# A change to a kernel

A Trainium2 kernel in raw Bass. Each change is traced through the code before it is run; then its result is given, and at the end why.

## The inputs

From the reference program:

~~~python
D_MODEL = 2048
BATCH = 1
SEQ = 512
DEPTH = 2
DEC_BATCH = 8
DEC_SEQ = 1
PAST_LEN = 4096
PAGE_SIZE = 128
HEAD_DIM = 128
H_HG = 4
H_ML = 6
H_RT = 6
W_HG = H_HG * HEAD_DIM
W_ML = H_ML * HEAD_DIM
W_RT = H_RT * HEAD_DIM
D_MIX = W_HG + W_ML + W_RT
CONV_W = 4
HG_CHUNK = 16
CHUNK = 64
ROPE_BASE = 10000.0
EPS = 1e-6
COL_SIZES = (W_HG, W_HG, W_HG,
             W_ML, W_ML, W_ML, H_ML, H_ML,
             W_RT, W_RT, W_RT,
             D_MIX)
N_IN = sum(COL_SIZES)
kernel_name = 'hymba_hgrn2_mlstm_retnet_step'
_drawn_inputs = setup_inputs
def setup_inputs(seed: int = 0) -> dict:
    key = jax.random.key(seed)
    ks = jax.random.split(key, 24)
    def nrm(k, shape, s):
        return s * jax.random.normal(k, shape, dtype=jnp.float32)
    return {
        'x_prompt': nrm(ks[0], (BATCH, SEQ, D_MODEL), 1.0),
        'x_sample': nrm(ks[1], (DEC_BATCH, DEC_SEQ, D_MODEL), 1.0),
        'state_hgrn': nrm(ks[2], (DEPTH, DEC_BATCH, H_HG, HEAD_DIM, HEAD_DIM), 0.5),
        'state_mlstm_C': nrm(ks[3], (DEPTH, DEC_BATCH, H_ML, HEAD_DIM, HEAD_DIM), 0.5),
        'state_mlstm_n': nrm(ks[4], (DEPTH, DEC_BATCH, H_ML, HEAD_DIM), 0.5),
        'state_mlstm_m': nrm(ks[5], (DEPTH, DEC_BATCH, H_ML), 1.0),
        'state_mlstm_conv': nrm(ks[6], (DEPTH, DEC_BATCH, CONV_W - 1, 2 * W_ML), 1.0),
        'state_ret': nrm(ks[7], (DEPTH, DEC_BATCH, H_RT, HEAD_DIM, HEAD_DIM), 0.5),
        'c_prompt': nrm(ks[8], (BATCH, D_MODEL), 1.0),
        'c_sample': nrm(ks[9], (DEC_BATCH, D_MODEL), 1.0),
        'g_norm': 1.0 + nrm(ks[10], (DEPTH, D_MODEL), 0.02),
        'w_ada': nrm(ks[11], (DEPTH, D_MODEL, 3 * D_MODEL), 0.5 * D_MODEL ** -0.5),
        'b_ada': nrm(ks[12], (DEPTH, 3 * D_MODEL), 0.02),
        'w_in': nrm(ks[13], (DEPTH, D_MODEL, N_IN), D_MODEL ** -0.5),
        'hgrn_lb': nrm(ks[14], (DEPTH, W_HG), 1.0),
        'mlstm_conv_w': nrm(ks[15], (DEPTH, CONV_W, 2 * W_ML), CONV_W ** -0.5),
        'mlstm_conv_b': nrm(ks[16], (DEPTH, 2 * W_ML), 0.02),
        'mlstm_b_i': nrm(ks[17], (DEPTH, H_ML), 0.1),
        'mlstm_b_f': jnp.linspace(3.0, 6.0, H_ML, dtype=jnp.float32)[None, :] + nrm(ks[18], (DEPTH, H_ML), 0.1),
        'mlstm_skip': 1.0 + nrm(ks[19], (DEPTH, W_ML), 0.02),
        'w_gn': 1.0 + nrm(ks[20], (DEPTH, D_MIX), 0.02),
        'w_out': nrm(ks[21], (DEPTH, D_MIX, D_MODEL), D_MIX ** -0.5),
        'g_final': 1.0 + nrm(ks[22], (D_MODEL,), 0.02),
    }
def setup_inputs(seed=0):
    import zlib
    import numpy as np
    out = dict(_drawn_inputs(seed))
    spreads = {}
    factors = {'mlstm_skip': 8.0, 'w_gn': 8.0, 'g_final': 2.826}
    for name, (base, spread) in spreads.items():
        noise = np.random.default_rng([zlib.crc32(name.encode()), seed]).standard_normal(out[name].shape)
        drawn = base * np.exp(spread * noise) if base else spread * noise
        out[name] = __import__('jax').numpy.asarray(drawn.astype(out[name].dtype))
    for name, factor in factors.items():
        out[name] = (out[name] * factor).astype(out[name].dtype)
    return out
~~~

## The kernel

This version passes the check below. Parts that the changes do not touch are left out, as marked.

~~~python
from contextlib import ExitStack
import numpy as np
import concourse.bass as bass
from concourse import mybir
F32 = mybir.dt.float32
F32R = mybir.dt.float32r
U8 = mybir.dt.uint8
ALU = mybir.AluOpType
ACT = mybir.ActivationFunctionType
P = 128
DEPTH, D, T, NS, HD = 2, 2048, 512, 8, 128
KB = D // P
TOK = T + NS
HALF = TOK // 2
CH = 128
NC = T // CH
H_HG, H_ML, H_RT = 4, 6, 6
NH = H_HG + H_ML + H_RT
W_HG, W_ML, W_RT = H_HG * HD, H_ML * HD, H_RT * HD
# ... lines 20 to 29 left out
LEVELS = 7
# ... lines 31 to 37 left out
LOW_CUT = 4
# ... lines 39 to 43 left out
N_PRM = R_LB + DEPTH * H_HG
N_BIAS = 3 * KB + KB
# ... lines 46 to 55 stand in the diff
    i = np.arange(128)
    c = np.zeros((128, N_CST), f)
    c[:, C_ID:C_ID + 128] = np.eye(128)
    for m in range(64):
        c[m + 64, C_ROT + m] = -1.0
        c[m, C_ROT + m + 64] = 1.0
    c[:, C_NEG:C_NEG + 128] = np.where(i[None, :] >= i[:, None], 0.0, -1e30)
    lm = np.zeros((128, LEVELS * 128), f)
    for v in range(LEVELS):
        h = 64 >> v
        same = i[:, None] // (2 * h) == i[None, :] // (2 * h)
        lm[:, 128 * v:128 * v + 128] = same & (i[:, None] // h % 2 == 0) & (i[None, :] // h % 2 == 1)
    inv = (f(10000.0) ** (-np.arange(64, dtype=f) / f(64))).astype(f)
    pos = np.concatenate([np.arange(T, dtype=f), np.full(NS, PAST, f)])
    ang = (pos[None, :] * inv[:, None]).astype(f)
    ang = np.concatenate([ang, ang], 0)
    for j in range(4):
# ... lines 73 to 78 stand in the diff
        hc[h, :, HC_D:HC_D + 128] = np.where(i[None, :] >= i[:, None], np.exp(lg * np.maximum(i[None, :] - i[:, None], 0)), 0)
        hc[h, :, HC_IN:HC_IN + T] = np.exp(lg * (np.arange(T) % CH + 1.0))[None, :]
# ... lines 81 to 94 stand in the diff
            return ctx.enter_context(nc.sbuf_tensor(name, list(shape), dt))
        def sem(name):
            return ctx.enter_context(nc.semaphore(name))
        pj = ctx.enter_context(nc.psum_tensor("pj", [P, 4, 512], F32))
        mx = ctx.enter_context(nc.psum_tensor("mx", [P, 4, 512], F32))
        cst = sb("cst", P, N_CST)
# ... lines 101 to 112 left out
        t1, t2, t3, t4 = (sb(n, P, TOK) for n in ("t1", "t2", "t3", "t4"))
        lev = sb("lev", P, LEVELS, T)
# ... lines 115 to 117 left out
        kt = t2[:, 0:T].rearrange("p (c t) -> p c t", c=NC)
        vt = v[:, 0:NC * (HD + 1)].rearrange("p (c t) -> p c t", c=NC)
        ho = k[:, 0:T].rearrange("p (c t) -> p c t", c=NC)
        st = sb("st", P, NC, HD + 1)
        ss = sb("ss", P, NS, HD)
        ct = sb("ct", P, HD)
        big = lev[:, 4:6, :].rearrange("p a b -> p (a b)")
# ... lines 125 to 137 stand in the diff
        rstd = sb("rstd", P, NC + 1)
        prm = sb("prm", P, N_PRM)
# ... lines 140 to 144 left out
        mod = sb("mod", P, 3 * KB, 9)
# ... lines 146 to 154 stand in the diff
        m6 = sb("m6", H_ML, NS)
        hos = sw
        y_kept = nc.dram_tensor("y_kept", [DEPTH, P, KB * TOK], F32, kind="Internal").ap()
        def y_tile(n):
# ... lines 159 to 164 stand in the diff
        ada_in = [sem(f"ada_in{j}") for j in range(RAW)]
        ada_used = sem("ada_used")
        adb_in = [sem(f"adb_in{j}") for j in range(ADA_SLOTS)]
        raw_in = [sem(f"raw_in{j}") for j in range(2)]
        hi_done, lo_done = sem("hi_done"), sem("lo_done")
        tile_done = sem("tile_done")
        y_saved = sem("y_saved")
        y_in = [sem(f"y_in{j}") for j in range(4)]
        o_hi, o_lo = sem("o_hi"), sem("o_lo")
        xt_ready, xt_taken = sem("xt_ready"), sem("xt_taken")
        silu_c, sct_ready, sct_taken = sem("silu_c"), sem("sct_ready"), sem("sct_taken")
        init_done, c_exp, lb_diff, lb_ln = sem("init_done"), sem("c_exp"), sem("lb_diff"), sem("lb_ln")
        prm_tr, prm_taken = sem("prm_tr"), sem("prm_taken")
        ada_taken, ada_sum, mod_ready = sem("ada_taken"), sem("ada_sum"), sem("mod_ready")
        ms_ready, rs_made = sem("ms_ready"), sem("rs_made")
        sq_ready, sq_used, rs_ready = sem("sq_ready"), sem("sq_used"), sem("rs_ready")
        h_hi, hn_ready, h_ready, hs_ready = sem("h_hi"), sem("hn_ready"), sem("h_ready"), sem("hs_ready")
# ... lines 182 to 188 stand in the diff
        as_ = {n: sem("a_" + n) for n in ("vt", "kt", "sr", "l1", "l2", "kk", "eb", "lev", "cvc",
                                          "cvo", "dt", "lg", "silu", "lgz", "z", "ct", "rs")}
        gsem = {n: sem("g_" + n) for n in ("proj", "a1", "v1", "a2", "tr", "col", "v2")}
        state_in, aux_in, stored = sem("state_in"), sem("aux_in"), sem("stored")
        fin_n, fin_t, fin_e, out_st = sem("fin_n"), sem("fin_t"), sem("fin_e"), sem("out_st")
# ... lines 194 to 219 left out
        def _(e):
# ... lines 221 to 232 left out
            for l in range(DEPTH):
# ... lines 234 to 281 left out
                for which, (count, base, kind, cols) in enumerate(GROUPS):
# ... lines 283 to 289 left out
                    def head(i, n0, nxt):
                        src, dst = state[kind]
# ... lines 292 to 296 left out
                        e.wait_ge(stored, (i * per + n0) * 16)
# ... lines 298 to 300 left out
                        e.dma_start(ss[:], src[l, :, bass.ds(i, 1)].rearrange("b h k v -> k (b h) v")).then_inc(state_in, 16)
                        if kind == "rt":
                            if isinstance(i, int) and i == 0:
# ... lines 304 to 314 stand in the diff
                            e.wait_ge(as_["cvo"], n + 1)
                            held(e)
                            for j in range(2):
                                cs = bass.ds(i * HD + j * W_ML, HD)
                                e.dma_start(conv_p[l, 0, :, cs], cvo[0:PAD, j, :]).then_inc(stored, 16)
                                e.dma_start(conv_s[l, :, PAD - 1, cs], cvo[PAD:PAD + NS, j, :]).then_inc(stored, 16)
                        e.wait_ge(vs["ss"], g + 1)
                        held(e)
                        e.dma_start(dst[l, :, bass.ds(i, 1)].rearrange("b h k v -> k (b h) v"), ss[:]).then_inc(stored, 16)
# ... lines 324 to 330 stand in the diff
                            held(e)
                            e.dma_start(c_p[l, 0, bass.ds(i, 1)].rearrange("h v k -> (h v) k"), ct[:]).then_inc(stored, 16)
                        else:
                            e.wait_ge(vs["chain"], g + 1)
                            held(e)
                            out = hg_p if kind == "hg" else rt_p
                            e.dma_start(out[l, 0, bass.ds(i, 1)].rearrange("h k v -> (h k) v"),
                                        st[:, NC - 1, 0:HD]).then_inc(stored, 16)
# ... lines 339 to 381 left out
        def _(e):
            def low(t, par):
                e.wait_ge(hi_done, t + 1)
                w = raw[:, 2 * par:2 * par + 2, :].rearrange("p a b -> p (a b)")
                for c in range(LOW_CUT):
                    cs = slice(c * KB * P // LOW_CUT, (c + 1) * KB * P // LOW_CUT)
# ... lines 388 to 403 left out
        def _(e):
            def quarter(par, part, ready=None, l=0):
# ... lines 406 to 412 left out
                                            start=(kb == 0 and m == 0), stop=(kb == KB - 1 and m == 2))
# ... lines 414 to 419 stand in the diff
                last = tr(mx[:, 2, kb * 9:kb * 9 + 9], crow[:, kb * P:(kb + 1) * P], 9)
# ... lines 421 to 440 left out
            for l in range(DEPTH):
# ... lines 442 to 501 left out
                for count, base, kind, _cols in GROUPS:
                    if kind == "ml":
# ... lines 504 to 514 left out
                        for what in range(3):
                            for c in range(NC):
# ... lines 517 to 523 stand in the diff
                                 lev[0:H_ML, 5, 64:64 + H_ML * NS], start=True, stop=True).then_inc(gsem["tr"], 1)
                        e.wait_ge(gsem["col"], l + 1)
                    def head(i, last_head):
# ... lines 527 to 529 left out
                        def sample_rows():
# ... lines 531 to 537 stand in the diff
                            for c in range(NC):
                                tr(mx[:, 1, c * HD:(c + 1) * HD], v[:, c * CH:(c + 1) * CH], P)
# ... lines 540 to 563 left out
                        def rot(j):
                            def run():
                                e.wait_ge(taken, ht(g, j))
                                src = (x0, x1)[j]
# ... lines 568 to 572 left out
                        def level_scores(vs_range):
                            def run():
                                for lv in vs_range:
# ... lines 576 to 582 left out
                                    for c in range(NC):
                                        cs = slice(c * CH, (c + 1) * CH)
# ... lines 585 to 590 left out
                                    last.then_inc(ps["score"], 1)
                            return run
                        def states_u():
                            e.wait_ge(vs["a"], g + 1)
                            e.wait_ge(vs["blk"], g + 1)
                            e.wait_ge(as_["vt"], g + 1)
                            e.wait_ge(as_["kt"], g + 1)
# ... lines 598 to 634 stand in the diff
                                e.wait_ge(as_["ct"], n + 1)
# ... lines 636 to 647 stand in the diff
                        def ml_conv():
# ... lines 649 to 651 left out
                            last.then_inc(ps["conv"], 1)
# ... lines 653 to 716 left out
        def _(e):
            def act(out, in_, func, **kw):
                return e.activation(out, in_, func, **kw)
# ... lines 720 to 747 left out
            for l in range(DEPTH):
# ... lines 749 to 767 left out
                for kb in range(KB):
                    e.wait_ge(hn_ready, l * KB + kb + 1)
                    act(hh[:, kb, 0:T], (t1, t2)[kb % 2][:, 0:T], ACT.Identity, bias=mod[:, kb, 0:1]).then_inc(h_hi, 1)
                for count, base, kind, _cols in GROUPS:
                    if kind == "ml":
# ... lines 773 to 781 left out
                        act(t3[0:H_ML, :], t3[0:H_ML, :], ACT.Exp, scale=-1.0)
# ... lines 783 to 789 stand in the diff
                        act(g8[:, 0:2, :], g8[:, 4:6, :], ACT.Exp)
                        act(g8[:, 2, :], g8[:, 3, :], ACT.Exp, scale=-1.0).then_inc(gsem["a2"], 1)
                    def head(i, last_head):
# ... lines 793 to 802 left out
                        def rows(scaled):
                            e.wait_ge(ps["tr"], g + 1)
                            act(vt[:, :, 0:HD], mx[:, 1, :].rearrange("p (c d) -> p c d", c=NC), ACT.Copy).then_inc(as_["vt"], 1)
                            if scaled == "ml":
                                e.wait_ge(vs["r"], n + 1)
                                for c in range(NC):
                                    last = act(kt[:, c, :], mx[:, 2, c * HD:(c + 1) * HD], ACT.Copy, scale=sm[:, 4 + c:5 + c])
                            else:
# ... lines 811 to 817 stand in the diff
                            act(dst, dst, ACT.Exp, scale=-1.0)
                            e.drain()
                            return act(dst, dst, ACT.Ln, bias=1.0)
                        def silu(dst, src, name, count):
                            e.wait_ge(vs[name], n + 1)
                            log1p_exp(dst, src).then_inc(as_["lg"], 1)
                            e.wait_ge(vs["ls"], count)
                            act(dst, dst, ACT.Exp).then_inc(as_["silu"], 1)
# ... lines 826 to 911 left out
        def _(e):
            def tt(out, a_, b_, op):
                return e.tensor_tensor(out, a_, b_, op)
            def ts(out, a_, s1, s2, op0, op1=None):
                return e.tensor_scalar(out, a_, s1, s2, op0, op1) if op1 is not None else e.tensor_scalar(out, a_, s1, None, op0)
            def stt(out, a_, s, b_, op0, op1):
                return e.scalar_tensor_tensor(out=out, in0=a_, scalar=s, in1=b_, op0=op0, op1=op1)
            def bc(ap, axis, n):
                return ap.unsqueeze(axis).broadcast_to([*ap.shape[:axis], n, *ap.shape[axis:]])
            def absolute(out, a_):
                return stt(out, a_, -1.0, a_, ALU.mult, ALU.max)
            def chunk_sums(out, a_, r):
                for c in range(NC):
                    cs = slice(c * CH, (c + 1) * CH)
                    e.tensor_tensor_scan(out[:, cs], ones[r, :], a_[:, cs], 0.0, ALU.mult, ALU.add)
            M, A_, S_, MAX, MIN = ALU.mult, ALU.add, ALU.subtract, ALU.max, ALU.min
            e.memset(sct[:], 0.0)
            e.memset(x0[:, 0:PAD], 0.0)
# ... lines 930 to 935 stand in the diff
            ts(e_row, e_row, 1.0, None, A_)
# ... lines 937 to 948 left out
            for l in range(DEPTH):
# ... lines 950 to 989 left out
                for count, base, kind, _cols in GROUPS:
                    if kind == "ml":
# ... lines 992 to 1007 left out
                        tt(g8[:, 4, :], g8[:, 6, :], g8[:, 3, :], S_)
                        tt(g8[:, 5, :], ig[:, T:TOK], g8[:, 3, :], S_)
# ... lines 1010 to 1016 stand in the diff
                        e.tensor_copy(lev[G, 4, :], m_)
# ... lines 1018 to 1023 left out
                        e.drain().then_inc(gsem["v2"], 1)
                        e.wait_ge(gsem["tr"], l + 1)
# ... lines 1026 to 1033 stand in the diff
                        g = i + (l * NH + base)
                        n = i + l * count
                        def log_sigmoid(dst, src, name):
                            stt(dst, src, 0.0, dst, MIN, S_)
                            e.drain().then_inc(vs[name], 1)
# ... lines 1039 to 1046 stand in the diff
                            for b in range(2):
                                tt(t1[:, b * HALF:(b + 1) * HALF], mx[:, 2 * j + b, 0:HALF],
# ... lines 1049 to 1052 left out
                        def conv(j, dst, name):
                            src = (x0, x1)[j]
# ... lines 1055 to 1065 left out
                        if kind == "rt":
# ... lines 1067 to 1074 left out
                            e.wait_ge(ps["score"], scorec(l, kind, i, 1))
# ... lines 1076 to 1078 left out
                        elif kind == "ml":
# ... lines 1080 to 1083 left out
                            for j in range(2):
                                e.tensor_copy(sm[:, 56 + j:57 + j], prm[:, bass.ds(i + (R_CB + j * H_ML), 1)])
                            gh = gcol[:, bass.ds(i, 1)].rearrange("p h w c -> p (h w) c")
# ... lines 1087 to 1093 stand in the diff
                               bc(sm[:, 0:4], 2, CH), A_)
                            e.tensor_copy(lev[:, 2, :], mx[:, 1, :])
# ... lines 1096 to 1118 left out
                        else:
# ... lines 1120 to 1142 left out
                            for lv in range(LEVELS):
                                x = 64 >> lv
                                nb = T // (2 * x)
                                src = t2[:, 0:T].rearrange("p (n y) -> p n y", y=2 * x)
# ... lines 1147 to 1156 left out
                            for lv in range(LEVELS):
# ... lines 1158 to 1164 left out
                                e.drain().then_inc(vs["lev"], 1)
                            for lv in range(-1, LEVELS):
                                e.wait_ge(ps["score"], scorec(l, kind, i, lv + 2))
# ... lines 1168 to 1170 left out
                                else:
                                    held(e)
                                    mk = lmask[:, 128 * lv:128 * lv + 128]
# ... lines 1174 to 1219 stand in the diff
                            tt(den, den, sm[:, 12:16], MAX)
# ... lines 1221 to 1264 stand in the diff
                                e.drain()
                                tt(var, var, mean, A_)
                                e.drain()
                            ts(var, var, EPS, None, A_)
# ... lines 1269 to 1276 stand in the diff
                                ts(hc_, hc_, bag[r, c, 0:1], rstd[r, c:c + 1], S_, M)
                        e.drain().then_inc(vs["ho"], 1)
                        e.wait_ge(as_["z"], g + 1)
                        tt(z, z, t4[:], M)
# ... lines 1281 to 1297 stand in the diff
                    e.wait_ge(tile_done, l * TILES + 4 * NH + n + 1)
# ... lines 1299 to 1308 left out
            for kb in range(KB):
                stt(o[:, kb, :], o[:, kb, :], bia[:, 3 * KB + kb:3 * KB + kb + 1], t3[:], M, M).then_inc(fin_n, 1)
_IN = ["x_prompt", "x_sample", "state_hgrn", "state_mlstm_C", "state_mlstm_n", "state_mlstm_m", "state_mlstm_conv",
# ... lines 1312 to 1317 left out
def kernel(**inputs):
    import concourse.bacc as bacc
# ... lines 1320 to 1326 stand in the diff
    for i, shape in enumerate(_OUT):
# ... lines 1328 to 1331 left out
~~~

## The check

Each version is built for the chip and then run in the instruction-level simulator with its race detector on. The run must end, and the outputs must be finite and agree with the reference within bounds. A version can fail by a data race, a semaphore race, a deadlock, NaN or inf, wrong values, a read of memory that it has not written, or a refusal by the build. The simulator fills memory that was never written with NaN and refuses most reads of bytes that still belong to an earlier tile. The race detector takes semaphore waits and drains, with what follows from them, as order. Queue order serves between TensorE's matmuls and transposes, except in the row-tile case below; on another engine it does not order a compute instruction's write after an earlier compute instruction's read, whatever the distance. It also counts as data races, when nothing orders them, two engines on one PSUM bank and 32-partition quadrant, reads included; two matmuls from different row tiles of one tiling mode into one bank and quadrant; and two Pool instructions in which different Q7 cores both read or both write the same 16 partitions, the cores being counted from each operand's start partition. A wait on an engine's compute instruction covers its earlier compute instructions. Most reads of SBUF or PSUM bytes last written under another tensor's name are refused, padding included.

## Change 1, to the kernel above

~~~diff
--- before.py
+++ after.py
@@ -46,10 +46,12 @@
 C_ID, C_ROT, C_NEG = 0, 128, 256
 C_SUM = 384
 C_ONE = C_SUM + 9
-N_CST = C_ONE + 128
+C_PAIR = C_ONE + 128
+N_CST = C_PAIR + 2
 HC_D, HC_IN, HC_ST, HC_CD, HC_G = 0, 128, 640, 641, 645
 N_HC = 653
-STORES = {"hg": 2, "ml": 8, "rt": 2}
+GR = 98
+STORES = {"hg": 2, "ml": 9, "rt": 2}
 STORES_PER_LAYER = 3 + sum(n * STORES[t] for n, t in ((H_HG, "hg"), (H_ML, "ml"), (H_RT, "rt")))
 def constants():
     f = np.float32
@@ -73,6 +75,9 @@
         for s in range(9):
             c[32 * j + s, C_SUM + s] = 1.0
     c[:, C_ONE:C_ONE + 128] = 1.0
+    for j in range(4):
+        for s in range(2):
+            c[32 * j + s, C_PAIR + s] = 1.0
     hc = np.zeros((H_RT, 128, N_HC), f)
     for h in range(H_RT):
         lg = np.log1p(-(2.0 ** (-5.0 - h)))
@@ -81,14 +86,11 @@
         hc[h, :, HC_ST] = np.exp(lg * (CH - 1.0 - i))
         hc[h, :, HC_CD:HC_CD + NC] = np.exp(lg * CH)
         hc[h, :, HC_G:HC_G + NS] = np.exp(lg)
-    sel = np.zeros((H_ML, H_ML, HD), f)
-    for h in range(H_ML):
-        sel[h, h] = 1.0
     rp = np.concatenate([np.cos(ang), np.sin(ang)], 1).astype(f)
-    return c, hc, rp, sel, lm
+    return c, hc, rp, lm
 def program(nc, x_prompt, x_sample, st_hg, st_c, st_n, st_m, st_conv, st_rt, c_prompt, c_sample, g_norm,
             w_ada, b_ada, w_in, hgrn_lb, conv_w, conv_b, b_i, b_f, skip, w_gn, w_out, g_final,
-            cst_d, hc_d, rope_d, sel_d, lm_d,
+            cst_d, hc_d, rope_d, lm_d,
             y_p, y_s, hg_p, c_p, n_p, m_p, conv_p, rt_p, hg_s, c_s, n_s, m_s, conv_s, rt_s):
     with ExitStack() as ctx:
         def sb(name, *shape, dt=F32):
@@ -125,13 +127,12 @@
         r6 = lev[0:H_ML, LEVELS - 1, :]
         levf = lev[:].rearrange("p a b -> p (a b)")
         hc, rope_t = levf[:, 0:N_HC], levf[:, N_HC:N_HC + 2 * TOK]
-        selh = sb("selh", H_ML, HD)
         cvr = sb("cvr", NS * PAD, 2, HD)
         cvc = sb("cvc", P, 2, NS * PAD)
         cvo = sb("cvo", PAD + NS, 2, HD)
-        nr = sb("nr", NS, HD)
-        sr = sb("sr", NS, 3, HD)
-        sw = sb("sw", NS, HD)
+        nr = sb("nr", P, HD)
+        sr = sb("sr", P, 3, HD)
+        sw = sb("sw", P, HD)
         sm = sb("sm", P, 64)
         bst = sb("bst", P, NC + 1, 6)
         bag = sb("bag", P, NC + 1, 2)
@@ -146,9 +147,9 @@
         ag = sb("ag", P, KB, 9)
         gw = sb("gw", P, KB, 2 * H_ML)
         gb = sb("gb", P, 2)
-        iw6 = sb("iw6", H_ML, T)
+        iw6 = lev[32:32 + H_ML, LEVELS - 1, :]
         gcol = sb("gcol", P, H_ML, 4, NC)
-        gs = sb("gs", NS, H_ML, 3)
+        gs = sb("gs", P, H_ML, 3)
         gsb = sb("gsb", P, H_ML, NS)
         g8 = sb("g8", H_ML, 12, NS)
         g4 = sb("g4", H_ML, 4, NC)
@@ -159,6 +160,7 @@
             return (t1, t2, t3, t4)[n % 4]
         ident = cst[:, C_ID:C_ID + 128]
         ones = cst[:, C_ONE:C_ONE + 128]
+        pair = cst[0:GR, C_PAIR:C_PAIR + 2]
         ssum = cst[:, C_SUM:C_SUM + 9]
         spare = sem("spare")
         const_in, x_in, prm_in, gates_in = sem("const_in"), sem("x_in"), sem("prm_in"), sem("gates_in")
@@ -182,7 +184,7 @@
         taken = sem("taken")
         out_added = sem("out_added")
         head_done = sem("head_done")
-        ps = {n: sem("p_" + n) for n in ("rot_q", "rot_k", "score", "tr", "u", "outer", "o", "os", "back", "cback",
+        ps = {n: sem("p_" + n) for n in ("rot_q", "rot_k", "score", "tr", "u", "o", "back", "cback",
                                          "conv", "bcast", "ostr")}
         vs = {n: sem("v_" + n) for n in ("qk", "a", "chain", "ss", "ho", "blk", "lev", "pred", "lf", "b",
                                          "conv_q", "conv_k", "ls", "lsz", "r", "qd", "osc", "nrow", "kw", "d1", "var")}
@@ -304,11 +306,11 @@
                                 e.dma_start(rope_t, rope_d).then_inc(aux_in, 16)
                             e.dma_start(hc, hc_d[bass.ds(i, 1)].rearrange("h p n -> (h p) n")).then_inc(aux_in, 16)
                         if kind == "ml":
-                            e.dma_start(selh[:], sel_d[bass.ds(i, 1)].rearrange("h p n -> (h p) n")).then_inc(aux_in, 16)
                             for j in range(2):
                                 e.dma_start(cvr[:, j, :], st_conv[l, :, :, bass.ds(i * HD + j * W_ML, HD)]
                                             .rearrange("b r d -> (b r) d")).then_inc(aux_in, 16)
-                            e.dma_start(nr[:], st_n[l, :, bass.ds(i, 1)].rearrange("b h d -> (b h) d")).then_inc(aux_in, 16)
+                            for s in range(2):
+                                e.dma_start(nr[s:GR:32, :], st_n[l, s::2, i, :]).then_inc(aux_in, 16)
                         for j in range(2):
                             load(t + 4 + j, j, nxt(j))
                         if kind == "ml":
@@ -324,7 +326,8 @@
                         if kind == "ml":
                             e.wait_ge(vs["nrow"], n + 1)
                             held(e)
-                            e.dma_start(n_s[l, :, bass.ds(i, 1)].rearrange("b h d -> (b h) d"), nr[:]).then_inc(stored, 16)
+                            for s in range(2):
+                                e.dma_start(n_s[l, s::2, i, :], nr[s:GR:32, :]).then_inc(stored, 16)
                             e.dma_start(n_p[l, 0, bass.ds(i, 1)].rearrange("h d -> d h"), st[:, NC - 1, HD:HD + 1],
                                         allow_slow_non_contiguous=True).then_inc(stored, 16)
                             e.wait_ge(as_["ct"], n + 1)
@@ -414,6 +417,8 @@
                 return last
             def tr(out, src, n):
                 return e.transpose(out, src, cst[0:n, C_ID:C_ID + n])
+            def turn(out, src, n):
+                return e.matmul(out, src, cst[0:n, C_ID:C_ID + n], start=True, stop=True)
             e.wait_ge(const_in, 32)
             e.wait_ge(silu_c, 1)
             for kb in range(KB):
@@ -517,7 +522,8 @@
                                 tr(mx[:, 1, (what * NC + c) * 8:(what * NC + c) * 8 + H_ML],
                                    lev[0:H_ML, 2 + what, c * CH:(c + 1) * CH], H_ML)
                         for what in range(3):
-                            tr(mx[0:NS, 2, what * 8:what * 8 + H_ML], g8[:, what, :], H_ML)
+                            for j in range(4):
+                                turn(mx[32 * j:32 * j + 2, 2, what * 8:what * 8 + H_ML], g8[:, what, 2 * j:2 * j + 2], H_ML)
                         e.matmul(mx[:, 3, 0:H_ML * NC], cst[0:H_ML, C_ONE:C_ONE + 128], lev[0:H_ML, 5, 0:H_ML * NC],
                                  start=True, stop=True)
                         e.matmul(mx[:, 3, 64:64 + H_ML * NS], cst[0:H_ML, C_ONE:C_ONE + 128],
@@ -531,7 +537,9 @@
                             e.wait_ge(vs["qk"], g + 1)
                             for j, src in enumerate((x1 if kind == "hg" else q, k, v)):
                                 s0 = PAD + T if (kind == "hg" and j == 0) else T
-                                last = tr(mx[0:NS, 3, j * HD:(j + 1) * HD], src[:, s0:s0 + NS], P)
+                                for s in range(4):
+                                    last = turn(mx[32 * s:32 * s + 2, 3, j * HD:(j + 1) * HD],
+                                                src[:, s0 + 2 * s:s0 + 2 * s + 2], P)
                             return last
                         def v_rows():
                             e.wait_ge(taken, ht(g, 2))
@@ -598,37 +606,36 @@
                             e.wait_ge(as_["sr"], g + 1)
                             w = HD + 1 if kind == "ml" else HD
                             for c in range(NC):
-                                last = e.matmul(mx[:, c // 2, (c % 2) * 129:(c % 2) * 129 + w], kt[:, c, :], vt[:, c, 0:w],
-                                                start=True, stop=True)
+                                last = e.matmul(mx[:, c, 0:w], kt[:, c, :], vt[:, c, 0:w], start=True, stop=True)
+                            lhs = sw if kind == "ml" else sr[:, 1, :]
+                            for j in range(4):
+                                r = slice(32 * j, 32 * j + 2)
+                                last = e.matmul(mx[:, j, 256:512], lhs[r, :], big[r, 0:256], start=True, stop=True)
                             last.then_inc(ps["u"], 1)
-                            lhs = sw[:] if kind == "ml" else sr[:, 1, :]
-                            for b in range(2):
-                                last = e.matmul(mx[:, 2 + b, :], lhs, big[0:NS, b * 512:(b + 1) * 512], start=True, stop=True)
-                            last.then_inc(ps["outer"], 1)
                         def outputs():
-                            e.wait_ge(vs["chain"], g + 1)
+                            e.wait_ge(vs["ss"], g + 1)
                             w = HD + 1 if kind == "ml" else HD
                             for c in range(NC):
-                                out = mx[:, c // 2, (c % 2) * 129:(c % 2) * 129 + w]
+                                out = mx[:, c, 0:w]
                                 last = e.matmul(out, a[:, c, :], vt[:, c, 0:w], start=True, stop=(c == 0))
                                 if c:
                                     last = e.matmul(out, qd[:, c * CH:(c + 1) * CH], st[:, c - 1, 0:w], start=False, stop=True)
-                            last.then_inc(ps["o"], 1)
-                            e.wait_ge(vs["ss"], g + 1)
                             if kind == "ml":
-                                for b in range(2):
-                                    last = e.matmul(mx[:, 2 + b, :], cst[0:NS, C_ONE:C_ONE + 128],
-                                                    lev[0:NS, b, :], start=True, stop=True)
+                                for j in range(4):
+                                    r = slice(32 * j, 32 * j + 2)
+                                    last = e.matmul(mx[:, j, 256:512], ones[r, :], lev[r, 0, 0:256], start=True, stop=True)
                             else:
                                 qs = x1[:, PAD + T:PAD + TOK] if kind == "hg" else q[:, T:TOK]
-                                for b in range(2):
-                                    last = e.matmul(mx[0:NS, 2 + b, :], qs,
-                                                    ss[:, 4 * b:4 * b + 4, :].rearrange("p s v -> p (s v)"),
+                                for j in range(4):
+                                    last = e.matmul(mx[32 * j:32 * j + 2, 3, 256:512], qs[:, 2 * j:2 * j + 2],
+                                                    ss[:, 2 * j:2 * j + 2, :].rearrange("p s v -> p (s v)"),
                                                     start=True, stop=True)
-                            last.then_inc(ps["os"], 1)
+                            last.then_inc(ps["o"], 1)
                         def ml_os():
                             e.wait_ge(vs["osc"], n + 1)
-                            tr(mx[0:NS, 2, 0:HD], sm[:, 40:48], P).then_inc(ps["ostr"], 1)
+                            for j in range(4):
+                                last = turn(mx[32 * j:32 * j + 2, 2, 0:HD], sm[:, 40 + 2 * j:42 + 2 * j], P)
+                            last.then_inc(ps["ostr"], 1)
                             tr(mx[:, 3, 128:256], st[:, NC - 1, 0:HD], P).then_inc(ps["cback"], 1)
                         def back():
                             if kind == "ml":
@@ -636,12 +643,13 @@
                             e.wait_ge(vs["ho"], g + 1)
                             for c in range(NC):
                                 tr(mx[:, 2, c * CH:(c + 1) * CH], ho[:, c, :], P)
-                            tr(mx[:, 3, 0:NS], hos[:], NS).then_inc(ps["back"], 1)
+                            tr(mx[:, 3, 0:GR], hos[0:GR, :], GR).then_inc(ps["back"], 1)
                         def ml_first():
                             e.wait_ge(head_done, g + 1)
                             e.wait_ge(aux_in, auxc(l, kind, i))
-                            e.matmul(mx[:, 0, :], selh[:], r6, start=True, stop=True)
-                            e.matmul(mx[:, 1, :], selh[:], iw6[:], start=True, stop=True)
+                            for j, row in enumerate((r6, iw6)):
+                                e.matmul(mx[:, j, :], cst[32 * j:32 * j + H_ML, C_ID + 32 * j + i:C_ID + 32 * j + i + 1]
+                                         .broadcast_to([H_ML, P]), row, start=True, stop=True)
                             for j in range(2):
                                 last = tr(mx[:, 3, 24 * j:24 * j + 24], cvr[:, j, :], NS * PAD)
                             last.then_inc(ps["bcast"], 1)
@@ -783,7 +791,7 @@
                         e.drain()
                         act(t3[0:H_ML, :], t3[0:H_ML, :], ACT.Ln, bias=1.0).then_inc(gsem["a1"], 1)
                         e.wait_ge(gsem["v1"], l + 1)
-                        act(iw6[:], iw6[:], ACT.Exp)
+                        act(iw6, iw6, ACT.Exp)
                         act(lev[0:H_ML, 3, :], lev[0:H_ML, 3, :], ACT.Exp)
                         act(lev[0:H_ML, 4, :], lev[0:H_ML, 4, :], ACT.Exp, scale=-1.0)
                         act(g4[:, 2, :], g4[:, 2, :], ACT.Exp)
@@ -811,7 +819,7 @@
                                 last = act(kt, mx[:, 2, :].rearrange("p (c d) -> p c d", c=NC), ACT.Copy,
                                            scale=hc[:, HC_ST:HC_ST + 1] if scaled == "rt" else 1.0)
                             last.then_inc(as_["kt"], 1)
-                            act(sr[:], mx[0:NS, 3, 0:3 * HD].rearrange("p (j d) -> p j d", j=3), ACT.Copy).then_inc(as_["sr"], 1)
+                            act(sr[0:GR], mx[0:GR, 3, 0:3 * HD].rearrange("p (j d) -> p j d", j=3), ACT.Copy).then_inc(as_["sr"], 1)
                         def log1p_exp(dst, src):
                             act(dst, src, ACT.Abs)
                             e.drain()
@@ -930,6 +938,9 @@
             e.memset(x1[:, 0:PAD], 0.0)
             e.memset(g4[:], 0.0)
             e.memset(bag[:], 1.0)
+            e.memset(gs[:], 1.0)
+            e.memset(nr[:], 0.0)
+            e.memset(mx[:], 0.0)
             e.drain().then_inc(init_done, 1)
             e.sem_inc(head_done, 1)
             e.wait_ge(c_exp, 1)
@@ -1010,7 +1021,7 @@
                         e.tensor_copy(g4[:, 1, :], r6[:, CH - 1:T:CH])
                         e.drain()
                         tt(g4[:, 2, :], g4[:, 1, :], g4[:, 0, :], A_)
-                        tt(iw6[:].rearrange("p (c t) -> p c t", c=NC), r6.rearrange("p (c t) -> p c t", c=NC),
+                        tt(iw6.rearrange("p (c t) -> p c t", c=NC), r6.rearrange("p (c t) -> p c t", c=NC),
                            bc(g4[:, 0, :], 2, CH), A_)
                         tt(lev[G, 3, :].rearrange("p (c t) -> p c t", c=NC), u6.rearrange("p (c t) -> p c t", c=NC),
                            bc(g4[:, 1, :], 2, CH), A_)
@@ -1026,8 +1037,10 @@
                         e.tensor_copy(gcol[:, :, 0:3, :].rearrange("p h w c -> p w c h"),
                                       mx[:, 1, 0:96].rearrange("p (w c x) -> p w c x", w=3, x=8)[:, :, :, 0:H_ML])
                         e.tensor_copy(gcol[:, :, 3, :], mx[:, 3, 0:H_ML * NC].rearrange("p (h c) -> p h c", c=NC))
-                        e.tensor_copy(gs[:].rearrange("p h w -> p w h"),
-                                      mx[0:NS, 2, 0:24].rearrange("p (w x) -> p w x", x=8)[:, :, 0:H_ML])
+                        for j in range(4):
+                            r = slice(32 * j, 32 * j + 2)
+                            e.tensor_copy(gs[r].rearrange("p h w -> p w h"),
+                                          mx[r, 2, 0:24].rearrange("p (w x) -> p w x", x=8)[:, :, 0:H_ML])
                         e.tensor_copy(gsb[:], mx[:, 3, 64:64 + H_ML * NS].rearrange("p (h s) -> p h s", s=NS))
                         e.drain().then_inc(gsem["col"], 1)
                     for i in range(0, count):
@@ -1039,8 +1052,7 @@
                         def gain():
                             e.tensor_copy(sm[:, 32:33], prm[:, bass.ds(i + (R_GN + base), 1)])
                         def blocks(src, dst):
-                            tt(dst.rearrange("p (s d) -> p s d", s=NS), bc(src, 1, NS),
-                               bc(cst[0:NS, C_ID:C_ID + NS], 2, HD), M)
+                            tt(dst.rearrange("p (s d) -> p s d", s=2), bc(src, 1, 2), bc(pair, 2, HD), M)
                         def rope(j, dst):
                             e.wait_ge(ps[("rot_q", "rot_k")[j]], n + 1)
                             tt(dst[:], (x0, x1)[j][:, PAD:PAD + TOK], rope_t[:, 0:TOK], M)
@@ -1087,7 +1099,7 @@
                             e.tensor_copy(sm[:, 0:8].rearrange("p (w c) -> p w c", w=2), gh[:, 0:2, :])
                             e.tensor_copy(sm[:, 12:20].rearrange("p (w c) -> p w c", w=2), gh[:, 2:4, :])
                             e.tensor_copy(sm[:, 24:32], gsb[:, bass.ds(i, 1)].rearrange("p h s -> p (h s)"))
-                            e.tensor_copy(sm[0:NS, 60:63], gs[:, bass.ds(i, 1)].rearrange("p h w -> p (h w)"))
+                            e.tensor_copy(sm[0:GR, 60:63], gs[0:GR, bass.ds(i, 1)].rearrange("p h w -> p (h w)"))
                             e.drain()
                             e.wait_ge(ps["bcast"], n + 1)
                             tt(dt[:].rearrange("p (c t) -> p c t", c=NC), mx[:, 0, :].rearrange("p (c t) -> p c t", c=NC),
@@ -1174,46 +1186,41 @@
                                     e.copy_predicated(a, bc(mk, 1, NC), bank)
                                 e.drain().then_inc(vs["pred"], 1)
                             e.drain().then_inc(vs["a"], 1)
+                        e.wait_ge(state_in, (g + 1) * 16)
+                        tt(ss[:], ss[:], bc(sm[:, 24:32], 2, HD), M)
                         e.wait_ge(as_["sr"], g + 1)
                         if kind == "ml":
-                            ts(sw[:], sr[:, 1, :], sm[0:NS, 61:62], None, M)
+                            ts(sw[0:GR], sr[0:GR, 1, :], sm[0:GR, 61:62], None, M)
                             e.drain()
                             e.wait_ge(aux_in, auxc(l, kind, i))
-                            stt(nr[:], nr[:], sm[0:NS, 60:61], sw[:], M, A_)
+                            stt(nr[0:GR], nr[0:GR], sm[0:GR, 60:61], sw[0:GR], M, A_)
                             e.drain().then_inc(vs["nrow"], 1)
-                            e.tensor_tensor_reduce(out=t3[0:NS, 0:HD], in0=nr[:], in1=sr[:, 0, :], scale=1.0, scalar=0.0,
-                                                   op0=M, op1=A_, accum_out=sm[0:NS, 63:64])
-                            ts(sw[:], sr[:, 2, :], sm[0:NS, 61:62], None, M)
+                            e.tensor_tensor_reduce(out=t3[0:GR, 0:HD], in0=nr[0:GR], in1=sr[0:GR, 0, :], scale=1.0, scalar=0.0,
+                                                   op0=M, op1=A_, accum_out=sm[0:GR, 63:64])
+                            ts(sw[0:GR], sr[0:GR, 2, :], sm[0:GR, 61:62], None, M)
                             e.memset(vt[:, :, HD:HD + 1], 1.0)
-                            blocks(sr[:, 1, :], big[0:NS, :])
-                            blocks(sr[:, 0, :], lev[0:NS, 0:2, :].rearrange("p a b -> p (a b)"))
+                            blocks(sr[0:GR, 1, :], big[0:GR, 0:256])
+                            blocks(sr[0:GR, 0, :], lev[0:GR, 0, 0:256])
                         else:
-                            blocks(sr[:, 2, :], big[0:NS, :])
+                            blocks(sr[0:GR, 2, :], big[0:GR, 0:256])
                         e.drain().then_inc(vs["blk"], 1)
-                        e.wait_ge(state_in, (g + 1) * 16)
                         e.wait_ge(ps["u"], g + 1)
                         w = HD + 1 if kind == "ml" else HD
                         for c in range(NC):
-                            uc = mx[:, c // 2, (c % 2) * 129:(c % 2) * 129 + w]
+                            uc = mx[:, c, 0:w]
                             if c == 0:
                                 e.tensor_copy(st[:, 0, 0:w], uc)
                             else:
                                 stt(st[:, c, 0:w], st[:, c - 1, 0:w], sm[:, 16 + c:17 + c], uc, M, A_)
                             e.drain()
                         e.drain().then_inc(vs["chain"], 1)
-                        tt(ss[:], ss[:], bc(sm[:, 24:32], 2, HD), M)
-                        e.drain()
-                        e.wait_ge(ps["outer"], g + 1)
-                        tt(ss[:].rearrange("p s v -> p (s v)"), ss[:].rearrange("p s v -> p (s v)"),
-                           mx[:, 2:4, :].rearrange("p b n -> p (b n)"), A_)
+                        ss4 = ss[:].rearrange("p (j s) v -> p j (s v)", s=2)
+                        tt(ss4, ss4, mx[:, 0:4, 256:512], A_)
                         e.drain().then_inc(vs["ss"], 1)
                         e.wait_ge(ps["o"], g + 1)
-                        ov = mx[:, 0:2, 0:258].rearrange("p b (c d) -> p b c d", c=2)
-                        hv = ho.rearrange("p (b c) d -> p b c d", b=2)
                         if kind == "ml":
                             den = sm[:, 34:38]
-                            den4 = den.rearrange("p (b c) -> p b c", b=2)
-                            e.tensor_copy(den4, ov[:, :, :, HD])
+                            e.tensor_copy(den, mx[:, 0:NC, HD])
                             e.drain()
                             absolute(den, den)
                             e.drain()
@@ -1221,44 +1228,40 @@
                             e.drain()
                             e.reciprocal(den, den)
                             e.drain()
-                            tt(hv, ov[:, :, :, 0:HD], den4.unsqueeze(3).broadcast_to([P, 2, 2, HD]), M)
+                            tt(ho, mx[:, 0:NC, 0:HD], bc(den, 2, HD), M)
                         else:
-                            e.tensor_copy(hv, ov[:, :, :, 0:HD])
+                            e.tensor_copy(ho, mx[:, 0:NC, 0:HD])
                         e.drain()
-                        e.wait_ge(ps["os"], g + 1)
                         if kind == "ml":
-                            qb = mx[:, 2:4, :].rearrange("p b n -> p (b n)")
-                            tt(big, ss[:].rearrange("p s v -> p (s v)"), qb, M)
+                            tt(big.rearrange("p (j n) -> p j n", j=4), ss4, mx[:, 0:4, 256:512], M)
                             e.drain()
                             e.reduce_sum(sm[:, 40:48], big.rearrange("p (s d) -> p s d", s=NS), axis=mybir.AxisListType.X)
-                            absolute(sm[0:NS, 63:64], sm[0:NS, 63:64])
+                            absolute(sm[0:GR, 63:64], sm[0:GR, 63:64])
                             e.drain().then_inc(vs["osc"], 1)
                             e.wait_ge(as_["lgz"], g + 1)
                             log_sigmoid(t4[:], z, "lsz")
-                            tt(sm[0:NS, 63:64], sm[0:NS, 63:64], sm[0:NS, 62:63], MAX)
-                            e.drain()
-                            e.reciprocal(sm[0:NS, 63:64], sm[0:NS, 63:64])
+                            tt(sm[0:GR, 63:64], sm[0:GR, 63:64], sm[0:GR, 62:63], MAX)
+                            e.drain()
+                            e.reciprocal(sm[0:GR, 63:64], sm[0:GR, 63:64])
                             e.drain()
                             e.wait_ge(ps["ostr"], n + 1)
-                            ts(hos[:], mx[0:NS, 2, 0:HD], sm[0:NS, 63:64], None, M)
+                            ts(hos[0:GR], mx[0:GR, 2, 0:HD], sm[0:GR, 63:64], None, M)
                         else:
-                            tt(big[0:NS, :].rearrange("p (s d) -> p s d", s=NS),
-                               mx[0:NS, 2:4, :].rearrange("p b (s d) -> p (b s) d", d=HD),
-                               bc(cst[0:NS, C_ID:C_ID + NS], 2, HD), M)
+                            tt(big[0:GR, 0:256].rearrange("p (s d) -> p s d", s=2),
+                               mx[0:GR, 3, 256:512].rearrange("p (s d) -> p s d", s=2), bc(pair, 2, HD), M)
                             e.wait_ge(as_["lgz"], g + 1)
                             log_sigmoid(t4[:], z, "lsz")
-                            e.reduce_sum(hos[:], big[0:NS, :].rearrange("p (s d) -> p d s", s=NS),
-                                         axis=mybir.AxisListType.X)
+                            tt(hos[0:GR], big[0:GR, 0:HD], big[0:GR, HD:2 * HD], A_)
                         e.drain()
                         for c in range(NC + 1):
-                            r = slice(0, P if c < NC else NS)
-                            e.bn_stats(bst[r, c, :], ho[:, c, :] if c < NC else hos[:])
+                            r = slice(0, P if c < NC else GR)
+                            e.bn_stats(bst[r, c, :], ho[:, c, :] if c < NC else hos[0:GR])
                         e.drain()
                         for c in range(NC + 1):
-                            r = slice(0, P if c < NC else NS)
+                            r = slice(0, P if c < NC else GR)
                             e.bn_aggr(bag[r, c, :], bst[r, c, :])
                         e.drain()
-                        for r, cs in ((slice(0, P), slice(0, NC)), (slice(0, NS), slice(NC, NC + 1))):
+                        for r, cs in ((slice(0, P), slice(0, NC)), (slice(0, GR), slice(NC, NC + 1))):
                             mean, var = bag[r, cs, 0], bag[r, cs, 1]
                             if kind == "hg":
                                 tt(mean, mean, mean, M)
@@ -1269,8 +1272,8 @@
                         e.drain().then_inc(vs["var"], 1)
                         e.wait_ge(as_["rs"], g + 1)
                         for c in range(NC + 1):
-                            r = slice(0, P if c < NC else NS)
-                            hc_ = ho[:, c, :] if c < NC else hos[:]
+                            r = slice(0, P if c < NC else GR)
+                            hc_ = ho[:, c, :] if c < NC else hos[0:GR]
                             if kind == "hg":
                                 ts(hc_, hc_, rstd[r, c:c + 1], None, M)
                             else:
@@ -1281,17 +1284,20 @@
                         e.drain()
                         e.wait_ge(ps["back"], g + 1)
                         dst = o[:, bass.ds(i + base, 1), :].rearrange("p h t -> p (h t)")
+                        def by_pair(ap):
+                            return ap.rearrange("p (j s) -> p j s", s=2)
+                        ho_s = mx[:, 3, 0:P].rearrange("p (j x) -> p j x", x=32)[:, :, 0:2]
                         if kind == "ml":
                             e.wait_ge(as_["ct"], n + 1)
                             ts(t2[:], q[:], sm[:, 33:34], None, M)
                             e.drain()
                             stt(t2[:, 0:T], mx[:, 2, :], sm[:, 32:33], t2[:, 0:T], M, A_)
-                            stt(t2[:, T:TOK], mx[:, 3, 0:NS], sm[:, 32:33], t2[:, T:TOK], M, A_)
+                            stt(by_pair(t2[:, T:TOK]), ho_s, sm[:, 32:33], by_pair(t2[:, T:TOK]), M, A_)
                             e.drain()
                             tt(dst, t2[:], z, M)
                         else:
                             stt(dst[:, 0:T], mx[:, 2, :], sm[:, 32:33], z[:, 0:T], M, M)
-                            stt(dst[:, T:TOK], mx[:, 3, 0:NS], sm[:, 32:33], z[:, T:TOK], M, M)
+                            stt(by_pair(dst[:, T:TOK]), ho_s, sm[:, 32:33], by_pair(z[:, T:TOK]), M, M)
                         e.drain().then_inc(head_done, 1)
                 for n in range(KB):
                     e.wait_ge(y_in[n % 4], (l * (KB // 4) + n // 4 + 1) * 16)
@@ -1320,7 +1326,7 @@
     from concourse.bass_utils import run_bass_kernel_spmd as run
     nc = bacc.Bacc("TRN2", target_bir_lowering=False, num_devices=1)
     arrays, args = {}, []
-    given = [(n, np.ascontiguousarray(inputs[n])) for n in _IN] + list(zip(("cst", "hc", "rope", "sel", "lm"), constants()))
+    given = [(n, np.ascontiguousarray(inputs[n])) for n in _IN] + list(zip(("cst", "hc", "rope", "lm"), constants()))
     for name, arr in given:
         arrays["in_" + name] = arr
         args.append(nc.dram_tensor("in_" + name, arr.shape, mybir.dt.from_np(arr.dtype), kind="ExternalInput").ap())
~~~

### Trace

1. Hunks in order.
- Constants: `C_PAIR` adds two columns, set at rows 32j+s; `GR = 98`; ml `STORES` 8→9; `sel`, `selh` removed.
- `nr`, `sr`, `sw`, `gs` grow to 128 partitions; `iw6` moves to `lev[32:38, 6, :]`.
- Semaphores `outer`, `os` removed.
- DMA queue: `selh` load dropped, `nr` loaded and stored as two partition-strided DMAs.
- TensorE: `turn` (plain matmul against identity); sample rows go to partitions 32j, 32j+1; `states_u`/`outputs` use bank c columns 0:w and bank j columns 256:512; `outputs` waits on `vs["ss"]`; `back` transposes 98 rows; `ml_first` uses a broadcast identity column.
- ScalarE: `iw6` Exp, `sr[0:GR]` copy.
- VectorE: memsets of `gs`, `nr`, `mx`; `iw6` add; `gs` copy by pair; `ss` scaling moved earlier; sample arithmetic on 0:98; `ho_s`.

2. DMA counts. `aux_in` for ml: before selh + 2 cvr + 1 nr = 4; now 2 + 2 = 4. `auxc` stays valid. `stored` for ml: 4 conv + ss + n_s + n_p + c_p = 8, matching the old constant; two `n_s` stores give 9, matching the new one.

3. `nr[s:GR:32]`: s=0 gives partitions 0, 32, 64, 96; s=1 gives 1, 33, 65, 97; source `s::2` gives samples s, s+2, s+4, s+6, so sample 2j+s sits on 32j+s. The partition step is in dim 0, and the Trainium skill ("DMA: Bandwidth & Descriptors") says the descriptor generator takes the partition from dim 0 only. `st_n[l, s::2, i, :]` indexes with plain `i`, while line 303 tests `isinstance(i, int)`. The loop that calls `head` is left out, so the type of `i` cannot be settled.

4. The `iw6` add: `tt(iw6..., r6..., bc(g4[:, 0, :]...))`. Both inputs start at partition 0 (`r6 = lev[0:6, 6]`, `g4`), the output at 32. The compiler check on start partitions concerns SBUF inputs, which agree. `act(iw6, iw6, Exp)` follows `gsem["v1"]`. `r6` occupies partitions 0:6 and `iw6` 32:38 of the same columns, so they are disjoint.

5. Can `iw6` survive six ml heads? In ml heads `big` is `lev[:, 4:6]`, `blocks` writes `lev[0:98, 0, 0:256]`, and `lev[:, 2, :]` is written. Level 6 starts at flat column 3072; `rope_t` ends at 653 + 1040 = 1693. No printed ml-head line touches level 6.

6. `ml_first`. j=0: lhsT `cst[0:6, i]`, rhs `r6`, partitions 0:6, out bank 0. j=1: lhsT `cst[32:38, 32+i]`, identity entry at row 32+i, rhs `iw6` at 32:38, out bank 1. Both operands of each matmul share a start. Row tiles 0 and 1 write different banks. The `cvr` transposes (24 rows from partition 0) write bank 3. No bank is shared across row tiles.

7. `states_u`. For c = 0..3, a full-K matmul writes `mx[:, c, 0:w]`; then j = 0..3 use two rows at 32j and write `mx[:, j, 256:512]`. The four row tiles go to four banks. Each bank receives one 128-row matmul and one small-row matmul; those are different tiling modes, while the race rule names row tiles of one mode. Bank 3 overwrites the sample rows in columns 0:384, which ScalarE copied: covered by `wait_ge(as_["sr"])`. Banks 1 and 2 are covered by `vt`, `kt` waits. The second `start=True` clears bits only; nothing accumulates, so column 0:w data stands.

8. Removed waits. `ps["outer"]`: `ps["u"]` now rides on the last outer matmul, and VectorE waits for it before any bank read. `vs["chain"]` in `outputs` is replaced by `vs["ss"]`, incremented by a later drain, which also covers `tt(ss4, ss4, mx[:, 0:4, 256:512])`. `ps["os"]` is folded into `ps["o"]` the same way.

9. Moved `ss` scaling. It follows `state_in`, which follows the `stored` wait on the DMA queue. `sm[:, 24:32]` for ml is written and drained before `ps["bcast"]`; for hg and rt the writers are left out; an `e.drain().then_inc(vs["a"], 1)` is printed just before the multiply. The drain on `vs["blk"]` separates it from the add. Mapping: `ss4[p, j, (s v)]` is sample 2j+s; bank j column 256+128s+v sums over rows 32j+r of lhs times src·pair[r, s], selecting r = s. Correct.

10. `outputs`. Group c: start, then accumulate `qd·st[c-1]`, closed before any later `start=True` in that bank. ml: `ones[32j:32j+2]` against `lev[32j.., 0, 0:256]` into bank j. Non-ml: K=128, out `mx[32j:32j+2, 3, 256:512]`, column tiles, after c=3 finished. Row s, block s' holds q(2j+s)·S(2j+s'); `pair` keeps s = s', and the two halves are added after the drain inside `log_sigmoid`.

11. Junk rows 2..31 and so on. `sr[0:98]` copies bank 3 rows that hold zeros from `memset(mx)` or earlier finite results; `pair` is zero there. ml: `gs` junk is 1.0, so the denominator is max(|·|, 1) and its reciprocal is finite. `nr` junk grows by one finite `sw` per head; the product with `sr` is two moderate values summed over 128. Non-ml `hos` junk is 0·finite = 0, variance EPS. All finite, provided stale bank contents are finite, which nothing printed contradicts. `bag[:, 4]` junk is covered by `bn_aggr` on 0:98. The ScalarE `rs` lines are left out; `bag` is memset over all partitions, which suits a full-width read.

12. ml tail. `ml_os` waits `vs["osc"]`, a drain after VectorE's reads of all four banks. It writes bank 2 rows 32j.. and bank 3 columns 128:256. VectorE then reads only bank 2, after `ostr`; ScalarE's `ct` copy concerns bank 3. `back` waits `as_["ct"]` and `vs["ho"]` before writing banks 2 and 3. `tr(mx[:, 3, 0:98], hos[0:98], 98)` places sample 2j+s at column 32j+s; `ho_s` picks columns 0,1,32,33,64,65,96,97, all written.

13. `memset(mx)` precedes the drain on `init_done`. The first printed TensorE write, `mx[:, 2, kb*9...]`, follows `const_in` and `silu_c`. Whether `silu_c` follows `init_done` lies in VectorE lines 937 to 948, left out. Likewise the first `nr` load comes many semaphore hops later, behind a `head_done` chain that begins after that drain.

14. Gate turns. `g8[:, what, 2j:2j+2]` is [6, 2], identity [6, 6], out two rows at 32j, bank 2, row tile 0. `gsem["tr"]` rides on a later matmul; the `gs[r]` copies read only written rows. SBUF: per-partition bytes barely change, `selh` and `iw6` are freed.

15. Weighing. No printed line shows a certain fault. Possible ones, in order met: a build refusal of the partition-strided DMA, plain `i`, or the broadcast lhsT; a race of `memset(mx)` with the first transposes, decided by unseen lines; mixed tiling modes in one bank. The riskiest new access is the bank j columns 256:512 write beside VectorE reads, closed by `e.wait_ge(vs["ss"], g + 1)` and `ps["u"]` on the last matmul. The version is expected to pass.

Verdict before the run: it passes the check (chance of passing: 57 in 100).

### Result

The version passed the check. It also gave the right result on a Trainium2 chip.

## Why change 1 passed

A near version failed with a data race:

~~~text
PsumBankConflict: PSUM bank conflict (core 0): DVE READ(mx) and the earlier PE WRITE(mx) both use PSUM bank 4, partitions 0-31, and nothing orders them: the earlier instruction is PE instruction #787 and engine DVE is only synchronized with PE instructions through #786.
Prior Instruction I-3570 :  PE Matmult out=[dt.float32@mx_set+256:[[2048, 128], [1, 256]]] in=[dt.float32@lev_set+2048:[[3584, 2], [1, 256]], dt.float32@sr_set+128:[[384, 2], [1, 128]]] start_tensor_calc=True stop_tensor_calc=True tile_size=(32, 128) tile_position=(0, 0) 
Current Instruction I-24989 : DVE TensorCopy wait:S[p_u]>=1 out=[dt.float32@st_set:[[516, 128], [1, 128]]] in=[dt.float32@mx_set:[[2048, 128], [1, 128]]] 
~~~

From that version to this one (the hunks that bear on the fault; 6 others are left out):

~~~diff
--- before.py
+++ after.py
@@ -608,12 +608,11 @@
                             for c in range(NC):
                                 last = e.matmul(mx[:, c, 0:w], kt[:, c, :], vt[:, c, 0:w], start=True, stop=True)
-                            last.then_inc(ps["u"], 1)
                             lhs = sw if kind == "ml" else sr[:, 1, :]
                             for j in range(4):
                                 r = slice(32 * j, 32 * j + 2)
                                 last = e.matmul(mx[:, j, 256:512], lhs[r, :], big[r, 0:256], start=True, stop=True)
-                            last.then_inc(ps["outer"], 1)
+                            last.then_inc(ps["u"], 1)
                         def outputs():
-                            e.wait_ge(vs["chain"], g + 1)
+                            e.wait_ge(vs["ss"], g + 1)
                             w = HD + 1 if kind == "ml" else HD
                             for c in range(NC):
@@ -1217,7 +1215,4 @@
                             e.drain()
                         e.drain().then_inc(vs["chain"], 1)
-                        tt(ss[:], ss[:], bc(sm[:, 24:32], 2, HD), M)
-                        e.drain()
-                        e.wait_ge(ps["outer"], g + 1)
                         ss4 = ss[:].rearrange("p (j s) v -> p j (s v)", s=2)
                         tt(ss4, ss4, mx[:, 0:4, 256:512], A_)
~~~

The weak place is `states_u`. The change puts the state products in `mx[:, c, 0:w]` and the sample outer products in `mx[:, j, 256:512]`, so all four banks hold both. Before, the chain read banks 0 and 1 while the outer products went to banks 2 and 3, which made an early `ps["u"]` safe.

The deciding rule is in the Trainium skill ("PSUM — Partial Sum Buffer"): two engines on one bank and quadrant collide even at disjoint columns. The message applies the same rule.

The near version raised `ps["u"]` before the `j` loop. I-24989, the copy into `st` of columns 0:128, waits `S[p_u]>=1`, which covers PE through #786. I-3570 is #787, the `j = 0` outer matmul: output `mx_set+256`, `big` at `lev_set+2048` (4 × 512), `sr[:, 1, :]` at `sr_set+128`. Both accesses start below column 512 of `mx` (offsets 256 and 0), so bank 4 is bank 0 of `mx`, which fits a place after the four banks of `pj`.

Here `last.then_inc(ps["u"], 1)` rides on the eighth and last matmul, so one wait covers all eight and the `ps["outer"]` wait can go. `e.wait_ge(vs["ss"], g + 1)` in `outputs` closes the reverse hazard: under `vs["chain"]`, writes to columns 0:w could meet VectorE's read of 256:512 (not run; the near version stopped earlier).

The trace in hindsight. Step 8 decided it, placing `ps["u"]` on the last outer matmul; step 15 named that access as the riskiest.

Step 5 is false in "No printed ml-head line touches level 6": `ml_first` reads `r6` and `iw6` there. No printed ml-head line writes it, so the conclusion stands.

Steps 3, 9, 11, 12 and 13 rested on left-out lines; the drain cited in step 9 sits in the hg branch only. Step 7 skipped bank 0.

The build accepted the partition-strided DMA, plain `i` and the broadcast lhsT. The detector reported no race for `memset(mx)` or for the mixed tiling modes in one bank. The correct chip run shows no harm from them in that run.

To carry over. When a change packs two matmul results into different columns of one PSUM bank, check that the reader's semaphore is incremented by the last matmul into that bank and quadrant or by a later one, and that the next matmul there waits for the reader's last access to any column.
